# A change to a kernel

A Trainium2 kernel in Tile for eight cores. Each change is traced through the code before it is run; then its result is given, and at the end why.

## The inputs

From the reference program:

~~~python
D_MODEL = 1024
BATCH = 1
SEQ = 256
DEPTH = 1
D_RNN = 1024
RNN_BLOCKS = 8
RNN_BW = D_RNN // RNN_BLOCKS
CONV_W = 4
LRU_C = 8.0
N_HEADS = 8
HEAD_DIM = 128
D_ATTN = N_HEADS * HEAD_DIM
MOBA_BLOCK = 256
MOBA_TOPK = 3
Q_CHUNK = 32
N_BRANCH = 2
D_FF = 2816
FFN_CONV_W = 3
D_IN = 2 * D_RNN + 3 * D_ATTN + N_BRANCH * D_MODEL
EPS = 1e-6
NEG = -1e30
kernel_name = "hybrid_rglru_moba_convffn_block"
_drawn_inputs = setup_float32
def setup_float32(seed: int = 0) -> dict:
    key = jax.random.key(0)
    ks = jax.random.split(key, 24)
    f32 = jnp.float32
    L = DEPTH
    def nrm(k, shape, scale):
        return jax.random.normal(k, shape, f32) * scale
    a0 = jax.random.uniform(ks[9], (L, D_RNN), f32, 0.9, 0.999)
    s0 = a0 ** (1.0 / LRU_C)
    lru_lambda = jnp.log(s0) - jnp.log1p(-s0)
    return {
        "x": jax.random.normal(ks[0], (BATCH, SEQ, D_MODEL), f32),
        "norm1_g": 1.0 + nrm(ks[1], (L, D_MODEL), 0.02),
        "w_in": nrm(ks[2], (L, D_MODEL, D_IN), D_MODEL ** -0.5),
        "conv_w": nrm(ks[3], (L, CONV_W, D_RNN), CONV_W ** -0.5),
        "conv_b": nrm(ks[4], (L, D_RNN), 0.01),
        "w_r": nrm(ks[5], (L, RNN_BLOCKS, RNN_BW, RNN_BW), RNN_BW ** -0.5),
        "b_r": nrm(ks[6], (L, RNN_BLOCKS, RNN_BW), 0.01),
        "w_i": nrm(ks[7], (L, RNN_BLOCKS, RNN_BW, RNN_BW), RNN_BW ** -0.5),
        "b_i": nrm(ks[8], (L, RNN_BLOCKS, RNN_BW), 0.01),
        "lru_lambda": lru_lambda,
        "q_norm_g": 1.0 + nrm(ks[10], (L, HEAD_DIM), 0.02),
        "k_norm_g": 1.0 + nrm(ks[11], (L, HEAD_DIM), 0.02),
        "w_proj_rnn": nrm(ks[12], (L, D_RNN, D_MODEL), D_RNN ** -0.5),
        "w_proj_attn": nrm(ks[13], (L, D_ATTN, D_MODEL), D_ATTN ** -0.5),
        "w_out": nrm(ks[14], (L, D_MODEL, D_MODEL), D_MODEL ** -0.5),
        "norm2_g": 1.0 + nrm(ks[15], (L, D_MODEL), 0.02),
        "w_up": nrm(ks[16], (L, D_MODEL, D_FF), D_MODEL ** -0.5),
        "w_gate": nrm(ks[17], (L, D_MODEL, D_FF), D_MODEL ** -0.5),
        "ffn_conv_w": nrm(ks[18], (L, FFN_CONV_W, D_FF), FFN_CONV_W ** -0.5),
        "ffn_conv_b": nrm(ks[19], (L, D_FF), 0.01),
        "w_down": nrm(ks[20], (L, D_FF, D_MODEL), D_FF ** -0.5),
    }
def setup_float32(seed=0):
    import zlib
    import numpy as np
    out = dict(_drawn_inputs(seed))
    spreads = {}
    factors = {'norm1_g': 7.048,
     'conv_b': 3.859,
     'b_r': 47.921,
     'b_i': 42.222,
     'q_norm_g': 8.0,
     'k_norm_g': 8.0,
     'norm2_g': 15.332,
     'ffn_conv_b': 43.837}
    for name, (base, spread) in spreads.items():
        noise = np.random.default_rng([zlib.crc32(name.encode()), seed]).standard_normal(out[name].shape)
        drawn = base * np.exp(spread * noise) if base else spread * noise
        out[name] = __import__('jax').numpy.asarray(drawn.astype(out[name].dtype))
    for name, factor in factors.items():
        out[name] = (out[name] * factor).astype(out[name].dtype)
    return out
def setup_inputs():
    return {k: jnp.asarray(v).astype(jnp.bfloat16) for k, v in setup_float32(0).items()}
~~~

## The kernel

This version passes the check below.

~~~python
from concourse import mybir
import concourse.bass as bass
from concourse.masks import make_identity
BF = mybir.dt.bfloat16
F32 = mybir.dt.float32
A = mybir.AluOpType
AF = mybir.ActivationFunctionType
X = mybir.AxisListType.X
C8 = ("core_a", "core_b", "hbm")
EPS = 1e-6
NEG = -1e30
def input_shard_spec():
    return {
        "conv_w": (None, None, C8), "conv_b": (None, C8),
        "w_r": (None, C8, None, None), "b_r": (None, C8, None),
        "w_i": (None, C8, None, None), "b_i": (None, C8, None),
        "lru_lambda": (None, C8), "norm2_g": (None, C8),
        "w_proj_rnn": (None, None, C8), "w_proj_attn": (None, None, C8), "w_out": (None, None, C8),
        "w_up": (None, None, C8), "w_gate": (None, None, C8),
        "ffn_conv_w": (None, None, C8), "ffn_conv_b": (None, C8),
        "w_down": (None, C8, None),
    }
def kernel(tc, ins, outs):
    nc = tc.nc
    ET = mybir.EngineType
    V, S, G, T = nc.vector, nc.scalar, nc.gpsimd, nc.tensor
    FT = [128, 128, 96]
    H = [slice(0, 128), slice(128, 256)]
    Q = [slice(q * 64, q * 64 + 64) for q in range(4)]
    def after(inst, *earlier):
        for e in earlier:
            tc.add_manual_dep(inst.ins, e.ins.name,
                              mybir.DependencyInfo(mybir.DependencyClass.Sync, mybir.DependencyReason.DATA),
                              reason="paced load")
    with tc.sbuf_pool(name="sb", bufs=1) as sb, tc.psum_pool(name="ps", bufs=1) as ps, \
            tc.manual_schedule(engines={ET.PE, ET.DVE, ET.Activation, ET.Pool}):
        n_mm = [0]
        def pt(shape, dt=F32, tag="mm", bufs=5):
            n_mm[0] += 1
            return ps.tile(shape, dt, name=f"{tag}{n_mm[0]}", tag=tag, bufs=bufs)
        def tpt(shape, dt=BF):
            return pt(shape, dt, "tp", 2)
        def st(shape, dt, name):
            return sb.tile(shape, dt, name=name)
        warm = ps.tile([128, 512], F32, name="warm")
        n_w = [0]
        def heat(src, n, cols):
            for _ in range(n):
                T.matmul(warm[:, 0:cols], lhsT=src[:, 0:128], rhs=src[:, 0:cols], start=True, stop=True)
        hot = st([128, 512], BF, "hot")
        V.memset(hot[:], 0.0)
        cst = st([128, 4], F32, "cst")
        V.memset(cst[:, 0:1], 1e-30)
        V.memset(cst[:, 1:2], -1.3862943611198906)
        V.memset(cst[:, 2:3], EPS)
        V.memset(cst[:, 3:4], 0.0)
        S.preload_act_table_set("natural_log_exp_and_others")
        oG = [st([128, 8, 128], BF, f"oG{h}") for h in range(2)]
        xt = [st([128, 1024], BF, f"xt{t}") for t in range(2)]
        nc.sync.dma_start(out=xt[0][:], in_=ins["x"][0, 0:128, :])
        pid = nc.sync.partition_id()
        pid_t = T.partition_id()
        S.dma_start(out=xt[1][:], in_=ins["x"][0, 128:256, :])
        def col(ap):
            return ap.rearrange("(c o) -> c o", o=1)
        pcl = st([128, 1], BF, "pcl")
        S.dma_start(out=pcl[:], in_=col(ins["lru_lambda"][0]))
        g1 = st([128, 8], BF, "g1")
        S.dma_start(out=g1[:], in_=ins["norm1_g"][0].rearrange("(p k) -> p k", k=8))
        w_in = ins["w_in"]
        def w_seg(seg, name):
            t = st([128, 8, 128], BF, name)
            nc.sync.dma_start(
                out=t[:], in_=w_in[0, :, bass.ds(pid * 128 + seg * 1024, 128)].rearrange("(p k) c -> p k c", k=8))
            return t
        wxr = w_seg(0, "wxr")
        pcc = st([128, 5], BF, "pcc")
        nc.sync.dma_start(out=pcc[:, 0:4], in_=ins["conv_w"][0].rearrange("k c -> c k"), allow_slow_non_contiguous=True)
        nc.sync.dma_start(out=pcc[:, 4:5], in_=col(ins["conv_b"][0]))
        wgr = w_seg(1, "wgr")
        wr = st([128, 128], BF, "wr")
        wi = st([128, 128], BF, "wi")
        nc.sync.dma_start(out=wr[:], in_=ins["w_r"][0, 0])
        nc.sync.dma_start(out=wi[:], in_=ins["w_i"][0, 0])
        wk = w_seg(3, "wk")
        wq = w_seg(2, "wq")
        wv = w_seg(4, "wv")
        wg0 = w_seg(5, "wg0")
        wg1 = w_seg(6, "wg1")
        fcp = st([4, 352], BF, "fcp")
        nc.sync.dma_start(out=fcp[0:3, :], in_=ins["ffn_conv_w"][0])
        nc.sync.dma_start(out=fcp[3:4, :], in_=ins["ffn_conv_b"][:, :])
        def w_proj(k):
            t = st([128, 8, 128], BF, k)
            d = nc.sync.dma_start(out=t[:], in_=ins[k][0].rearrange("(p k) c -> p k c", k=8))
            return t, d
        wa, _ = w_proj("w_proj_attn")
        wp, _ = w_proj("w_proj_rnn")
        wo, _ = w_proj("w_out")
        wu = st([128, 8, 352], BF, "wu")
        wg = st([128, 8, 352], BF, "wg")
        ld_f = []
        for w, k in ((wu, "w_up"), (wg, "w_gate")):
            src = ins[k][0].rearrange("(k p) c -> p k c", p=128)
            for j in range(4):
                ld_f.append(nc.sync.dma_start(out=w[:, j * 2:j * 2 + 2, :], in_=src[:, j * 2:j * 2 + 2, :]))
        wd, ld_d = [], []
        for f in range(3):
            w = st([FT[f], 1024], BF, f"wd{f}")
            ld_d.append(nc.sync.dma_start(out=w[:], in_=ins["w_down"][0, f * 128:f * 128 + FT[f], :]))
            wd.append(w)
        idb = st([128, 128], BF, "idb")
        make_identity(nc, idb[:])
        pcb = st([128, 2], BF, "pcb")
        pcn = st([128, 3], BF, "pcn")
        G.dma_start(out=pcn[:, 0:1], in_=col(ins["k_norm_g"][0]))
        G.dma_start(out=pcb[:, 0:1], in_=col(ins["b_r"][0, 0]))
        G.dma_start(out=pcb[:, 1:2], in_=col(ins["b_i"][0, 0]))
        G.dma_start(out=pcn[:, 1:2], in_=col(ins["q_norm_g"][0]))
        G.dma_start(out=pcn[:, 2:3], in_=col(ins["norm2_g"][0]))
        mask = st([128, 256], F32, "mask")
        G.memset(mask[:], 0.0)
        G.affine_select(out=mask[:, 128:256], in_=mask[:, 128:256], compare_op=A.is_ge, fill=NEG, base=0,
                        pattern=[[-1, 128]], channel_multiplier=1)
        mhalf = st([128, 2], F32, "mhalf")
        V.memset(mhalf[:], -0.5)
        onesm = st([128, 128], BF, "onesm")
        V.memset(onesm[:], 1.0 / 128)
        onesc = st([128, 1], BF, "onesc")
        V.memset(onesc[:], 1.0)
        xrp = st([128, 259], BF, "xrp")
        V.memset(xrp[:, 0:3], 0.0)
        upp = st([128, 3, 258], BF, "upp")
        V.memset(upp[:, :, 0:2], 0.0)
        heat(hot, 3, 512)
        idf = st([128, 128], F32, "idf")
        V.tensor_copy(out=idf[:], in_=idb[:])
        g1f = st([128, 8], F32, "g1f")
        V.tensor_copy(out=g1f[:], in_=g1[:])
        lam = st([128, 1], F32, "lam")
        V.tensor_copy(out=lam[:], in_=pcl[:])
        xT = st([128, 8, 256], BF, "xT")
        tps = [pt([128, 2, 256], BF) for b in range(4)]
        for t in range(2):
            xv = xt[t][:].rearrange("p (d k) -> p d k", k=8)
            for k in range(8):
                T.transpose(tps[k // 2][:, k % 2, H[t]], xv[:, :, k], idb[:])
        ss = st([128, 2], F32, "ss")
        junk = st([128, 1024], BF, "junk")
        ss2 = st([128, 2], F32, "ss2")
        rs = st([128, 2], F32, "rs")
        eb = st([128, 2], F32, "eb")
        sp = st([128, 8], F32, "sp")
        def xT_evac(k, e):
            src = tps[k // 2][:, k % 2, :]
            if e == "s":
                S.activation(xT[:, k, :], src, AF.Copy, scale=g1f[:, k:k + 1])
            else:
                V.tensor_scalar(out=xT[:, k, :], in0=src, scalar1=g1f[:, k:k + 1], scalar2=None, op0=A.mult)
        def rms_stats():
            S.activation(rs[:], ss[:], AF.Ln, scale=1.0 / 1024, bias=cst[:, 2:3])
            S.activation(rs[:], rs[:], AF.Exp, scale=-0.5)
        S.activation(junk[:], xt[0][:], AF.Square, accum_out=ss[:, 0:1])
        S.activation(junk[:, 0:512], xt[1][:, 0:512], AF.Square, accum_out=ss2[:, 0:1])
        V.tensor_tensor_reduce(out=junk[:, 512:1024], in0=xt[1][:, 512:1024], in1=xt[1][:, 512:1024], scale=1.0, scalar=0.0,
                               op0=A.mult, op1=A.add, accum_out=ss2[:, 1:2])
        V.tensor_add(out=ss[:, 1:2], in0=ss2[:, 0:1], in1=ss2[:, 1:2])
        rms_stats()
        for k in range(6):
            xT_evac(k, "v")
        xT_evac(6, "s")
        xT_evac(7, "s")
        S.activation(sp[:, 0:1], lam[:], AF.Abs)
        S.activation(sp[:, 1:2], sp[:, 0:1], AF.Exp, scale=-1.0)
        pc = st([128, 5], F32, "pc")
        V.tensor_copy(out=pc[:], in_=pcc[:])
        V.tensor_scalar(out=sp[:, 2:3], in0=sp[:, 1:2], scalar1=1.0, scalar2=None, op0=A.add)
        dg = st([128, 4, 128], BF, "dg")
        for j in range(3):
            V.tensor_scalar(out=dg[:, j, :], in0=idb[:], scalar1=pc[:, j:j + 1], scalar2=None, op0=A.mult)
        hb = st([128, 2], F32, "hb")
        c1 = st([128, 1], F32, "c1")
        pn = st([128, 3], F32, "pn")
        yaG = [st([128, 8, 128], BF, f"yaG{h}") for h in range(2)]
        ybG = [st([128, 8, 128], BF, f"ybG{h}") for h in range(2)]
        mgG = [st([128, 8, 64], BF, f"mgG{q}") for q in range(4)]
        x2G = [st([128, 2, 8, 64], BF, f"x2G{h}") for h in range(2)]
        sqG = st([128, 8, 2], F32, "sqG")
        rsG = [[st([128, 8, 64], BF, f"rsG{h}{c}") for c in range(2)] for h in range(2)]
        shared = yaG + ybG + mgG + x2G + [sqG] + rsG[0] + rsG[1] + oG
        with tc.collective(replica_groups=[list(range(8))], sems=20, shared_outs=[s[:] for s in shared]) as cc:
            n_s = [0]
            def send(dst, src, **kw):
                sem = cc.sems[n_s[0]]
                n_s[0] += 1
                n = cc.remote_dma_broadcast_einops(dst, src, remote_sem=sem, **kw)
                cc.wait_inc(sem, n, acquire=[dst])
            GK = dict(repeat="R (i k) f -> S (R i) k f", sizes=dict(k=8))
            GP = dict(repeat="R p f -> S p R f")
            def chan_major(w, p, ks=range(8)):
                for k in ks:
                    T.matmul(p[:], lhsT=w[:, k, :], rhs=xT[:, k, :], start=(k == 0), stop=(k == 7))
            pxr = pt([128, 256])
            rbp = pt([128, 256])
            for t in range(2):
                T.matmul(rbp[:, H[t]], lhsT=rs[:, t:t + 1].to_broadcast([128, 128]), rhs=idf[:], start=True, stop=True)
            rb = st([128, 256], F32, "rb")
            S.activation(rb[:], rbp[:], AF.Copy)
            S.activation(sp[:, 3:4], sp[:, 2:3], AF.Ln)
            S.preload_act_table_set("exp_and_others")
            chan_major(wxr, pxr)
            V.tensor_mul(out=xrp[:, 3:259], in0=pxr[:], in1=rb[:])
            V.tensor_scalar(out=dg[:, 3, :], in0=idb[:], scalar1=pc[:, 3:4], scalar2=None, op0=A.mult)
            V.scalar_tensor_tensor(out=sp[:, 4:5], in0=sp[:, 2:3], scalar=-1.0, in1=sp[:, 1:2], op0=A.add, op1=A.subtract)
            V.tensor_scalar(out=sp[:, 7:8], in0=lam[:], scalar1=-1.0, scalar2=0.0, op0=A.mult, op1=A.max)
            V.tensor_scalar(out=hb[:], in0=pcb[:], scalar1=0.5, scalar2=None, op0=A.mult)
            heat(hot, 1, 512)
            pgr = pt([128, 256])
            chan_major(wgr, pgr, range(3))
            pxa = pt([128, 256])
            for j in range(4):
                T.matmul(pxa[:], lhsT=dg[:, j, :], rhs=xrp[:, j:j + 256], start=(j == 0), stop=(j == 3))
            chan_major(wgr, pgr, range(3, 8))
            xab = st([128, 256], BF, "xab")
            V.tensor_scalar(out=xab[:], in0=pxa[:], scalar1=pc[:, 4:5], scalar2=None, op0=A.add)
            pr_ = pt([128, 256])
            T.matmul(pr_[:], lhsT=wr[:], rhs=xab[:], start=True, stop=True)
            pi_ = pt([128, 256])
            T.matmul(pi_[:], lhsT=wi[:], rhs=xab[:], start=True, stop=True)
            V.scalar_tensor_tensor(out=sp[:, 5:6], in0=sp[:, 3:4], scalar=sp[:, 4:5], in1=sp[:, 7:8], op0=A.subtract, op1=A.add)
            V.tensor_scalar(out=c1[:], in0=sp[:, 5:6], scalar1=-4.0, scalar2=None, op0=A.mult)
            V.tensor_copy(out=pn[:], in_=pcn[:])
            V.tensor_scalar(out=eb[:], in0=ss[:], scalar1=EPS / 1024, scalar2=EPS * EPS, op0=A.mult, op1=A.add)
            gr = st([128, 256], F32, "gr")
            V.tensor_mul(out=gr[:], in0=pgr[:], in1=rb[:])
            thr = st([128, 256], F32, "thr")
            S.activation(thr[:], pr_[:], AF.Tanh, bias=hb[:, 0:1], scale=0.5)
            gs = st([128, 256], F32, "gs")
            S.activation(gs[:], gr[:], AF.Square, scale=0.044715 ** 0.5)
            ar = st([128, 256], F32, "ar")
            S.activation(ar[:], thr[:], AF.Exp, bias=c1[:], scale=c1[:])
            tl = st([128, 256], F32, "tl")
            S.activation(tl[:], thr[:], AF.Tanh, bias=c1[:], scale=c1[:])
            thi = st([128, 256], F32, "thi")
            S.activation(thi[:], pi_[:], AF.Tanh, bias=hb[:, 1:2], scale=0.5)
            V.scalar_tensor_tensor(out=gs[:], in0=gs[:], scalar=1.0, in1=gr[:], op0=A.add, op1=A.mult)
            tg = st([128, 256], F32, "tg")
            S.activation(tg[:], gs[:], AF.Tanh, scale=0.7978845608028654)
            S.preload_act_table_set("natural_log_exp_and_others")
            a2 = st([128, 256], F32, "a2")
            G.tensor_mul(out=a2[:], in0=ar[:], in1=ar[:])
            pk = pt([128, 256])
            chan_major(wk, pk)
            kb = st([128, 256], BF, "kb")
            V.tensor_copy(out=kb[:], in_=pk[:])
            ksq = st([128, 256], BF, "ksq")
            V.tensor_mul(out=ksq[:], in0=kb[:], in1=kb[:])
            pq = pt([128, 256])
            chan_major(wq, pq, range(4))
            pks = tpt([128, 2], F32)
            for t in range(2):
                T.matmul(pks[:, t:t + 1], lhsT=ksq[:, H[t]], rhs=onesc[:], start=(t == 0), stop=(t == 1))
            chan_major(wq, pq, range(4, 8))
            heat(hot, 2, 512)
            rk = st([128, 2], F32, "rk")
            V.scalar_tensor_tensor(out=rk[:], in0=eb[:], scalar=128.0, in1=pks[:], op0=A.mult, op1=A.add)
            m2 = st([128, 256], F32, "m2")
            V.scalar_tensor_tensor(out=m2[:], in0=a2[:], scalar=1.0, in1=tl[:], op0=A.add, op1=A.mult)
            G.tensor_tensor(out=rk[:], in0=rk[:], in1=mhalf[:], op=A.pow)
            ix = st([128, 256], F32, "ix")
            G.tensor_scalar(out=ix[:], in0=thi[:], scalar1=1.0, scalar2=None, op0=A.add)
            G.tensor_mul(out=ix[:], in0=ix[:], in1=xab[:])
            prk = tpt([128, 256], F32)
            for t in range(2):
                T.matmul(prk[:, H[t]], lhsT=rk[:, t:t + 1].to_broadcast([128, 128]), rhs=idf[:], start=True, stop=True)
            qb = st([128, 256], BF, "qb")
            V.tensor_copy(out=qb[:], in_=pq[:])
            qsq = st([128, 256], BF, "qsq")
            V.tensor_mul(out=qsq[:], in0=qb[:], in1=qb[:])
            qT = st([128, 256], BF, "qT")
            V.tensor_scalar(out=qT[:], in0=qb[:], scalar1=pn[:, 1:2], scalar2=128 ** 0.5, op0=A.mult, op1=A.mult)
            V.scalar_tensor_tensor(out=gr[:], in0=tg[:], scalar=1.0, in1=gr[:], op0=A.add, op1=A.mult)
            pqs = tpt([128, 2], F32)
            for t in range(2):
                T.matmul(pqs[:, t:t + 1], lhsT=qsq[:, H[t]], rhs=onesc[:], start=(t == 0), stop=(t == 1))
            kT = st([128, 256], BF, "kT")
            V.scalar_tensor_tensor(out=kT[:], in0=kb[:], scalar=pn[:, 0:1], in1=prk[:], op0=A.mult, op1=A.mult)
            rqs = st([128, 2], F32, "rqs")
            V.scalar_tensor_tensor(out=rqs[:], in0=eb[:], scalar=128.0, in1=pqs[:], op0=A.mult, op1=A.add)
            heat(hot, 3, 512)
            psc = []
            for t in range(2):
                n = 128 * (t + 1)
                p = pt([128, 256])
                T.matmul(p[:, 0:n], lhsT=qT[:, H[t]], rhs=kT[:, 0:n], start=True, stop=True)
                psc.append(p)
            sm = st([128, 8], F32, "sm")
            pv = pt([128, 2, 128])
            for t in range(2):
                for k in range(8):
                    T.matmul(pv[:, t, :], lhsT=xT[:, k, H[t]], rhs=wv[:, k, :], start=(k == 0), stop=(k == 7))
            vv = st([128, 2, 128], BF, "vv")
            smk, pes = [], []
            for t in range(2):
                n = 128 * (t + 1)
                z = st([128, 256], F32, f"smk{t}")
                V.tensor_tensor_reduce(out=z[:, 0:n], in0=psc[t][:, 0:n], in1=mask[:, 256 - n:256], scale=1.0,
                                       scalar=-3e38, op0=A.add, op1=A.max, accum_out=sm[:, t:t + 1])
                smk.append(z)
            mu = st([128, 256], F32, "mu")
            S.activation(mu[:], m2[:], AF.Ln, scale=-1.0, bias=cst[:, 0:1])
            S.activation(mu[:], mu[:], AF.Exp, scale=0.5, bias=cst[:, 1:2])
            S.activation(rqs[:], rqs[:], AF.Ln)
            S.activation(rqs[:], rqs[:], AF.Exp, scale=-0.5)
            V.scalar_tensor_tensor(out=sm[:, 2:3], in0=sm[:, 0:1], scalar=-1.0, in1=rqs[:, 0:1], op0=A.mult, op1=A.mult)
            G.tensor_mul(out=ix[:], in0=ix[:], in1=mu[:])
            hh = st([128, 256], F32, "hh")
            V.tensor_tensor_scan(out=hh[:], data0=ar[:], data1=ix[:], initial=0.0, op0=A.mult, op1=A.add)
            V.scalar_tensor_tensor(out=sm[:, 3:4], in0=sm[:, 1:2], scalar=-1.0, in1=rqs[:, 1:2], op0=A.mult, op1=A.mult)
            for t in range(2):
                n = 128 * (t + 1)
                pe = st([128, 256], BF, f"pe{t}")
                S.activation(pe[:, 0:n], smk[t][:, 0:n], AF.Exp, bias=sm[:, 2 + t:3 + t], scale=rqs[:, t:t + 1],
                             accum_out=sm[:, 4 + t:5 + t])
                pes.append(pe)
            for t in range(2):
                S.activation(vv[:, t, :], pv[:, t, :], AF.Copy, scale=rs[:, t:t + 1])
            ya = [st([128, 128], BF, f"ya{h}") for h in range(2)]
            yb = [st([128, 128], BF, f"yb{h}") for h in range(2)]
            tpp = [tpt([128, 2, 128]) for t in range(2)]
            prT = [st([128, 2, 128], BF, f"prT{t}") for t in range(2)]
            py = [pt([128, 128]) for t in range(2)]
            pgb = [pt([128, 256]) for j in range(2)]
            def normalize(t):
                n = 128 * (t + 1)
                V.reciprocal(sm[:, 6 + t:7 + t], sm[:, 4 + t:5 + t])
                V.tensor_scalar(out=pes[t][:, 0:n], in0=pes[t][:, 0:n], scalar1=sm[:, 6 + t:7 + t], scalar2=None, op0=A.mult)
                for b in range(t + 1):
                    T.transpose(tpp[t][:, b, :], pes[t][:, H[b]], idb[:])
            def attn(t):
                V.tensor_copy(out=prT[t][:, 0:t + 1, :], in_=tpp[t][:, 0:t + 1, :])
                for b in range(t + 1):
                    T.matmul(py[t][:], lhsT=vv[:, b, :], rhs=prT[t][:, b, :], start=(b == 0), stop=(b == t))
            def attn_out(t):
                i = V.tensor_copy(out=yb[t][:], in_=py[t][:])
                send(ybG[t][:], yb[t][:], **GK)
                return i
            def gated_lru(h):
                V.tensor_mul(out=ya[h][:], in0=hh[:, H[h]], in1=gr[:, H[h]])
                send(yaG[h][:], ya[h][:], **GK)
            S.preload_act_table_set("gelu_apprx_tanh_and_others")
            chan_major(wg0, pgb[0])
            gated_lru(0)
            normalize(0)
            gated_lru(1)
            normalize(1)
            chan_major(wg1, pgb[1], range(1))
            attn(0)
            chan_major(wg1, pgb[1], range(1, 3))
            attn(1)
            attn_out(0)
            chan_major(wg1, pgb[1], range(3, 8))
            th = []
            def branch_gate(j):
                g = st([128, 256], F32, f"gb{j}")
                V.tensor_mul(out=g[:], in0=pgb[j][:], in1=rb[:])
                S.activation(g[:], g[:], AF.Tanh, scale=0.5)
                th.append(g)
            i_y = attn_out(1)
            after(ld_f[0], i_y)
            after(ld_f[1], i_y)
            branch_gate(0)
            branch_gate(1)
            x2b = [st([128, 128], BF, f"x2b{h}") for h in range(2)]
            m0 = st([128, 256], F32, "m0")
            m1 = [st([128, 64], F32, f"m1{q}") for q in range(4)]
            mgb = [st([128, 64], BF, f"mgb{q}") for q in range(4)]
            def proj_rnn(h):
                pa = pt([128, 128])
                for k in range(8):
                    T.matmul(pa[:], lhsT=wp[:, k, :], rhs=yaG[h][:, k, :], start=(k == 0), stop=(k == 7))
                V.scalar_tensor_tensor(out=m0[:, H[h]], in0=th[0][:, H[h]], scalar=1.0, in1=pa[:], op0=A.add, op1=A.mult)
            def merge(qs):
                for q in qs:
                    pb = pt([128, 64])
                    for k in range(8):
                        T.matmul(pb[:], lhsT=wa[:, k, :], rhs=ybG[q // 2][:, k, q % 2 * 64:q % 2 * 64 + 64],
                                 start=(k == 0), stop=(k == 7))
                    V.scalar_tensor_tensor(out=m1[q][:], in0=th[1][:, Q[q]], scalar=1.0, in1=pb[:], op0=A.add, op1=A.mult)
                for q in qs:
                    i = V.tensor_add(out=mgb[q][:], in0=m1[q][:], in1=m0[:, Q[q]])
                    send(mgG[q][:], mgb[q][:], **GK)
                return i
            proj_rnn(0)
            merge((0, 1))
            proj_rnn(1)
            i_mg = merge((2, 3))
            after(ld_f[2], i_mg)
            fT = tpt([128, 3, 4])
            for f in range(3):
                n = FT[f]
                T.transpose(fT[0:n, f, :], fcp[:, f * 128:f * 128 + n], idb[0:4, 0:4])
            txc = tpt([128, 256])
            for t in range(2):
                T.transpose(txc[:, H[t]], xt[t][:, bass.ds(pid_t * 128, 128)], idb[:])
            xcT = st([128, 256], F32, "xcT")
            S.activation(xcT[:], txc[:], AF.Copy)
            xg2 = st([128, 256], F32, "xg2")
            S.activation(xg2[:], xcT[:], AF.Copy, scale=pn[:, 2:3])
            fc = st([128, 3, 4], F32, "fc")
            V.tensor_copy(out=fc[:, 0:2, :], in_=fT[:, 0:2, :])
            V.tensor_copy(out=fc[0:96, 2, :], in_=fT[0:96, 2, :])
            hg = st([128, 1], F32, "hg")
            V.tensor_scalar(out=hg[:], in0=pn[:, 2:3], scalar1=0.5, scalar2=None, op0=A.mult)
            heat(hot, 2, 512)
            fdg = st([128, 3, 3, 128], BF, "fdg")
            def mk_fdg(f):
                n = FT[f]
                for j in range(3):
                    V.tensor_scalar(out=fdg[0:n, f, j, :], in0=idb[0:n, :], scalar1=fc[0:n, f, j:j + 1], scalar2=None, op0=A.mult)
            x2q = [st([128, 128], BF, f"x2q{h}") for h in range(2)]
            for q in range(4):
                h, hq = q // 2, slice(q % 2 * 64, q % 2 * 64 + 64)
                pw = pt([128, 64])
                for k in range(8):
                    T.matmul(pw[:], lhsT=wo[:, k, :], rhs=mgG[q][:, k, :], start=(k == 0), stop=(k == 7))
                xg = st([128, 64], BF, f"x2g{q}")
                i_x2 = V.scalar_tensor_tensor(out=xg[:], in0=pw[:], scalar=hg[:], in1=xg2[:, Q[q]], op0=A.mult, op1=A.add)
                send(x2G[h][:, q % 2, :, :], xg[:], **GP)
                V.scalar_tensor_tensor(out=x2b[h][:, hq], in0=pw[:], scalar=0.5, in1=xcT[:, Q[q]], op0=A.mult, op1=A.add)
                if q % 2:
                    S.activation(x2q[h][:], x2b[h][:], AF.Square)
            for d in ld_f[3:] + ld_d:
                after(d, i_x2)
            heat(hot, 3, 512)
            psq = tpt([128, 2], F32)
            sq = st([128, 2], F32, "sq")
            def mean_squares():
                for h in range(2):
                    T.matmul(psq[:, h:h + 1], lhsT=x2q[h][:], rhs=onesc[:], start=(h == 0), stop=(h == 1))
                V.tensor_copy(out=sq[:], in_=psq[:])
                send(sqG[:], sq[:], **GP)
            rs2 = st([128, 2], F32, "rs2")
            rb2 = []
            rhl = st([128, 4], BF, "rhl")
            def rms2():
                V.tensor_reduce(out=rs2[:], in_=sqG[:].rearrange("p r o -> p o r"), axis=X, op=A.add)
                V.tensor_scalar(out=rs2[:], in0=rs2[:], scalar1=1.0 / 1024, scalar2=EPS, op0=A.mult, op1=A.add)
                G.tensor_tensor(out=rs2[:], in0=rs2[:], in1=mhalf[:], op=A.pow)
                V.tensor_copy(out=rhl[:, 0:2], in_=rs2[:])
                V.tensor_sub(out=rhl[:, 2:4], in0=rs2[:], in1=rhl[:, 0:2])
            def rms2b():
                rp = tpt([128, 256], F32)
                for h in range(2):
                    for j in range(2):
                        T.matmul(rp[:, H[h]], lhsT=rhl[:, 2 * j + h:2 * j + h + 1].to_broadcast([128, 128]), rhs=idb[:],
                                 start=(j == 0), stop=(j == 1))
                r = st([128, 256], F32, "rb2")
                S.activation(r[:], rp[:], AF.Copy)
                for h in range(2):
                    rb2.append(r[:, H[h]])
            def ffn_mm(w, h, ks=range(8), p=None, qs=None):
                if p is None:
                    p = pt([128, 3, 128])
                for k in ks:
                    for f in (0, 2, 1):
                        n = FT[f]
                        if qs is None:
                            o, r = p[0:n, f, :], x2G[h][:, :, k, :]
                        else:
                            o, r = p[0:n, f, qs * 64:qs * 64 + 64], x2G[h][:, qs, k, :]
                        T.matmul(o, lhsT=w[:, k, f * 128:f * 128 + n], rhs=r,
                                 start=(k == 0 and f == 0 and not qs), stop=(k == 7 and f == 1))
                return p
            def up_scale(h):
                V.tensor_mul(out=upp[:, 0:2, 2 + h * 128:130 + h * 128], in0=pu[h][:, 0:2, :],
                             in1=rb2[h].unsqueeze(1).to_broadcast([128, 2, 128]))
                V.tensor_mul(out=upp[0:96, 2, 2 + h * 128:130 + h * 128], in0=pu[h][0:96, 2, :], in1=rb2[h][0:96, :])
            def conv(h):
                pcv = pt([128, 3, 128])
                for f in (0, 2, 1):
                    n = FT[f]
                    for j in range(3):
                        T.matmul(pcv[0:n, f, :], lhsT=fdg[0:n, f, j, 0:n], rhs=upp[0:n, f, h * 128 + j:h * 128 + j + 128],
                                 start=(f == 0 and j == 0), stop=(f == 1 and j == 2))
                return pcv
            def gelu(h):
                ge = st([128, 3, 128], BF, f"ge{h}")
                for f in range(3):
                    n = FT[f]
                    S.activation(ge[0:n, f, :], pcv[h][0:n, f, :], AF.Gelu_apprx_tanh, bias=fc[0:n, f, 3:4])
                return ge
            def gated(h):
                a = st([128, 3, 128], BF, f"act{h}")
                V.tensor_mul(out=a[:, 0:2, :], in0=ge[h][:, 0:2, :], in1=pg[h][:, 0:2, :])
                V.tensor_mul(out=a[0:96, 2, :], in0=ge[h][0:96, 2, :], in1=pg[h][0:96, 2, :])
                return a
            def sc_evac(eng, dst, src, h):
                if eng is S:
                    S.activation(dst, src, AF.Copy, scale=rs2[:, h:h + 1])
                else:
                    V.tensor_scalar(out=dst, in0=src, scalar1=rs2[:, h:h + 1], scalar2=None, op0=A.mult)
            def down(h, c, parts):
                ob = st([128, 8, 64], BF, f"ob{h}{c}")
                m = 8 // parts
                for g in range(parts):
                    p = pt([128, m, 64])
                    for f in range(3):
                        n = FT[f]
                        T.matmul(p[:], lhsT=act[h][0:n, f, :],
                                 rhs=wd[f][:].rearrange("p (s c) -> p s c", s=8)[:, g * m:g * m + m, c * 64:c * 64 + 64],
                                 start=(f == 0), stop=(f == 2))
                    sc_evac(S if (g + c) % 2 == 0 else V, ob[:, g * m:g * m + m, :], p[:], h)
                send(rsG[h][c][:], ob[:], rearrange="R p S f -> S p R f")
            def total(h, cs):
                n = 64 * len(cs)
                po = pt([128, n])
                for j, c in enumerate(cs):
                    o = po[:, j * 64:j * 64 + 64]
                    T.matmul(o, lhsT=x2b[h][:], rhs=idb[:, c * 64:c * 64 + 64], start=True, stop=False)
                    for r in range(8):
                        T.matmul(o, lhsT=idb[:], rhs=rsG[h][c][:, r, :], start=False, stop=(r == 7))
                fin = st([128, n], BF, f"fin{h}{cs[0]}")
                V.tensor_copy(out=fin[:], in_=po[:])
                send(oG[h][:, :, cs[0] * 64:cs[0] * 64 + n], fin[:], **GP)
            pu, pg, pcv, ge, act = [], [], [], [], []
            pu.append(ffn_mm(wu, 0, range(4), qs=0))
            mean_squares()
            for f in range(3):
                mk_fdg(f)
            rms2()
            ffn_mm(wu, 0, range(4), pu[0], qs=1)
            ffn_mm(wu, 0, range(4, 6), pu[0])
            pu.append(ffn_mm(wu, 1, range(6)))
            for h in range(2):
                ffn_mm(wu, h, range(6, 8), pu[h])
            pg.append(ffn_mm(wg, 0, range(6)))
            rms2b()
            up_scale(0)
            up_scale(1)
            ffn_mm(wg, 0, range(6, 8), pg[0])
            pg.append(ffn_mm(wg, 1, range(4)))
            pcv.append(conv(0))
            ge.append(gelu(0))
            act.append(gated(0))
            pcv.append(conv(1))
            ge.append(gelu(1))
            ffn_mm(wg, 1, range(4, 8), pg[1])
            act.append(gated(1))
            down(0, 0, 2)
            down(0, 1, 2)
            down(1, 0, 2)
            down(1, 1, 4)
            total(0, (0, 1))
            total(1, (0,))
            total(1, (1,))
        for h in range(2):
            (nc.sync if h == 0 else S).dma_start(out=outs[0][0, H[h], :], in_=oG[h][:].rearrange("p r c -> p (r c)"))
~~~

## The check

Each version is built for the chip and then run in the instruction-level simulator with its race detector on. The run must end, and the outputs must be finite and agree with the reference within bounds. A version can fail by a data race, a semaphore race, a deadlock, NaN or inf, wrong values, a read of memory that it has not written, or a refusal by the build. The simulator fills memory that was never written with NaN and refuses most reads of bytes that still belong to an earlier tile. Tile gives a tile its slot at its first write; tiles of one tag take their slots in the order in which the code first writes them, while other ready work may be reordered; a deadlock over slots is found when the kernel is built.

## Change 1, to the kernel above

~~~diff
--- before.py
+++ after.py
@@ -77,13 +77,13 @@
         pcc = st([128, 5], BF, "pcc")
         nc.sync.dma_start(out=pcc[:, 0:4], in_=ins["conv_w"][0].rearrange("k c -> c k"), allow_slow_non_contiguous=True)
         nc.sync.dma_start(out=pcc[:, 4:5], in_=col(ins["conv_b"][0]))
-        wgr = w_seg(1, "wgr")
+        wk = w_seg(3, "wk")
         wr = st([128, 128], BF, "wr")
         wi = st([128, 128], BF, "wi")
         nc.sync.dma_start(out=wr[:], in_=ins["w_r"][0, 0])
         nc.sync.dma_start(out=wi[:], in_=ins["w_i"][0, 0])
-        wk = w_seg(3, "wk")
         wq = w_seg(2, "wq")
+        wgr = w_seg(1, "wgr")
         wv = w_seg(4, "wv")
         wg0 = w_seg(5, "wg0")
         wg1 = w_seg(6, "wg1")
@@ -96,7 +96,7 @@
             return t, d
         wa, _ = w_proj("w_proj_attn")
         wp, _ = w_proj("w_proj_rnn")
-        wo, _ = w_proj("w_out")
+        wo, ld_wo = w_proj("w_out")
         wu = st([128, 8, 352], BF, "wu")
         wg = st([128, 8, 352], BF, "wg")
         ld_f = []
@@ -215,12 +215,12 @@
             V.tensor_scalar(out=sp[:, 7:8], in0=lam[:], scalar1=-1.0, scalar2=0.0, op0=A.mult, op1=A.max)
             V.tensor_scalar(out=hb[:], in0=pcb[:], scalar1=0.5, scalar2=None, op0=A.mult)
             heat(hot, 1, 512)
-            pgr = pt([128, 256])
-            chan_major(wgr, pgr, range(3))
+            pk = pt([128, 256])
+            chan_major(wk, pk, range(4))
             pxa = pt([128, 256])
             for j in range(4):
                 T.matmul(pxa[:], lhsT=dg[:, j, :], rhs=xrp[:, j:j + 256], start=(j == 0), stop=(j == 3))
-            chan_major(wgr, pgr, range(3, 8))
+            chan_major(wk, pk, range(4, 8))
             xab = st([128, 256], BF, "xab")
             V.tensor_scalar(out=xab[:], in0=pxa[:], scalar1=pc[:, 4:5], scalar2=None, op0=A.add)
             pr_ = pt([128, 256])
@@ -228,66 +228,58 @@
             pi_ = pt([128, 256])
             T.matmul(pi_[:], lhsT=wi[:], rhs=xab[:], start=True, stop=True)
             V.scalar_tensor_tensor(out=sp[:, 5:6], in0=sp[:, 3:4], scalar=sp[:, 4:5], in1=sp[:, 7:8], op0=A.subtract, op1=A.add)
+            V.tensor_copy(out=pn[:], in_=pcn[:])
             V.tensor_scalar(out=c1[:], in0=sp[:, 5:6], scalar1=-4.0, scalar2=None, op0=A.mult)
-            V.tensor_copy(out=pn[:], in_=pcn[:])
+            kb = st([128, 256], BF, "kb")
+            V.tensor_copy(out=kb[:], in_=pk[:])
             V.tensor_scalar(out=eb[:], in0=ss[:], scalar1=EPS / 1024, scalar2=EPS * EPS, op0=A.mult, op1=A.add)
-            gr = st([128, 256], F32, "gr")
-            V.tensor_mul(out=gr[:], in0=pgr[:], in1=rb[:])
+            ksq = st([128, 256], BF, "ksq")
+            V.tensor_mul(out=ksq[:], in0=kb[:], in1=kb[:])
             thr = st([128, 256], F32, "thr")
             S.activation(thr[:], pr_[:], AF.Tanh, bias=hb[:, 0:1], scale=0.5)
-            gs = st([128, 256], F32, "gs")
-            S.activation(gs[:], gr[:], AF.Square, scale=0.044715 ** 0.5)
             ar = st([128, 256], F32, "ar")
             S.activation(ar[:], thr[:], AF.Exp, bias=c1[:], scale=c1[:])
             tl = st([128, 256], F32, "tl")
             S.activation(tl[:], thr[:], AF.Tanh, bias=c1[:], scale=c1[:])
+            a2 = st([128, 256], F32, "a2")
+            S.activation(a2[:], ar[:], AF.Square)
             thi = st([128, 256], F32, "thi")
             S.activation(thi[:], pi_[:], AF.Tanh, bias=hb[:, 1:2], scale=0.5)
-            V.scalar_tensor_tensor(out=gs[:], in0=gs[:], scalar=1.0, in1=gr[:], op0=A.add, op1=A.mult)
-            tg = st([128, 256], F32, "tg")
-            S.activation(tg[:], gs[:], AF.Tanh, scale=0.7978845608028654)
-            S.preload_act_table_set("natural_log_exp_and_others")
-            a2 = st([128, 256], F32, "a2")
-            G.tensor_mul(out=a2[:], in0=ar[:], in1=ar[:])
-            pk = pt([128, 256])
-            chan_major(wk, pk)
-            kb = st([128, 256], BF, "kb")
-            V.tensor_copy(out=kb[:], in_=pk[:])
-            ksq = st([128, 256], BF, "ksq")
-            V.tensor_mul(out=ksq[:], in0=kb[:], in1=kb[:])
             pq = pt([128, 256])
-            chan_major(wq, pq, range(4))
+            chan_major(wq, pq, range(3))
             pks = tpt([128, 2], F32)
             for t in range(2):
                 T.matmul(pks[:, t:t + 1], lhsT=ksq[:, H[t]], rhs=onesc[:], start=(t == 0), stop=(t == 1))
-            chan_major(wq, pq, range(4, 8))
-            heat(hot, 2, 512)
+            chan_major(wq, pq, range(3, 8))
             rk = st([128, 2], F32, "rk")
             V.scalar_tensor_tensor(out=rk[:], in0=eb[:], scalar=128.0, in1=pks[:], op0=A.mult, op1=A.add)
-            m2 = st([128, 256], F32, "m2")
-            V.scalar_tensor_tensor(out=m2[:], in0=a2[:], scalar=1.0, in1=tl[:], op0=A.add, op1=A.mult)
             G.tensor_tensor(out=rk[:], in0=rk[:], in1=mhalf[:], op=A.pow)
-            ix = st([128, 256], F32, "ix")
-            G.tensor_scalar(out=ix[:], in0=thi[:], scalar1=1.0, scalar2=None, op0=A.add)
-            G.tensor_mul(out=ix[:], in0=ix[:], in1=xab[:])
-            prk = tpt([128, 256], F32)
-            for t in range(2):
-                T.matmul(prk[:, H[t]], lhsT=rk[:, t:t + 1].to_broadcast([128, 128]), rhs=idf[:], start=True, stop=True)
             qb = st([128, 256], BF, "qb")
             V.tensor_copy(out=qb[:], in_=pq[:])
             qsq = st([128, 256], BF, "qsq")
             V.tensor_mul(out=qsq[:], in0=qb[:], in1=qb[:])
             qT = st([128, 256], BF, "qT")
             V.tensor_scalar(out=qT[:], in0=qb[:], scalar1=pn[:, 1:2], scalar2=128 ** 0.5, op0=A.mult, op1=A.mult)
-            V.scalar_tensor_tensor(out=gr[:], in0=tg[:], scalar=1.0, in1=gr[:], op0=A.add, op1=A.mult)
+            m2 = st([128, 256], F32, "m2")
+            V.scalar_tensor_tensor(out=m2[:], in0=a2[:], scalar=1.0, in1=tl[:], op0=A.add, op1=A.mult)
+            pgr = pt([128, 256])
+            chan_major(wgr, pgr, range(3))
             pqs = tpt([128, 2], F32)
             for t in range(2):
                 T.matmul(pqs[:, t:t + 1], lhsT=qsq[:, H[t]], rhs=onesc[:], start=(t == 0), stop=(t == 1))
+            prk = tpt([128, 256], F32)
+            for t in range(2):
+                T.matmul(prk[:, H[t]], lhsT=rk[:, t:t + 1].to_broadcast([128, 128]), rhs=idf[:], start=True, stop=True)
+            chan_major(wgr, pgr, range(3, 8))
+            rqs = st([128, 2], F32, "rqs")
+            V.scalar_tensor_tensor(out=rqs[:], in0=eb[:], scalar=128.0, in1=pqs[:], op0=A.mult, op1=A.add)
+            G.tensor_tensor(out=rqs[:], in0=rqs[:], in1=mhalf[:], op=A.pow)
+            mu = st([128, 256], F32, "mu")
+            G.tensor_scalar(out=mu[:], in0=m2[:], scalar1=-0.0625, scalar2=0.5, op0=A.mult, op1=A.pow)
             kT = st([128, 256], BF, "kT")
             V.scalar_tensor_tensor(out=kT[:], in0=kb[:], scalar=pn[:, 0:1], in1=prk[:], op0=A.mult, op1=A.mult)
-            rqs = st([128, 2], F32, "rqs")
-            V.scalar_tensor_tensor(out=rqs[:], in0=eb[:], scalar=128.0, in1=pqs[:], op0=A.mult, op1=A.add)
-            heat(hot, 3, 512)
+            ix = st([128, 256], F32, "ix")
+            V.scalar_tensor_tensor(out=ix[:], in0=thi[:], scalar=1.0, in1=xab[:], op0=A.add, op1=A.mult)
             psc = []
             for t in range(2):
                 n = 128 * (t + 1)
@@ -299,6 +291,10 @@
             for t in range(2):
                 for k in range(8):
                     T.matmul(pv[:, t, :], lhsT=xT[:, k, H[t]], rhs=wv[:, k, :], start=(k == 0), stop=(k == 7))
+            gr = st([128, 256], F32, "gr")
+            V.tensor_mul(out=gr[:], in0=pgr[:], in1=rb[:])
+            gs = st([128, 256], F32, "gs")
+            S.activation(gs[:], gr[:], AF.Square, scale=0.044715 ** 0.5)
             vv = st([128, 2, 128], BF, "vv")
             smk, pes = [], []
             for t in range(2):
@@ -307,22 +303,20 @@
                 V.tensor_tensor_reduce(out=z[:, 0:n], in0=psc[t][:, 0:n], in1=mask[:, 256 - n:256], scale=1.0,
                                        scalar=-3e38, op0=A.add, op1=A.max, accum_out=sm[:, t:t + 1])
                 smk.append(z)
-            mu = st([128, 256], F32, "mu")
-            S.activation(mu[:], m2[:], AF.Ln, scale=-1.0, bias=cst[:, 0:1])
-            S.activation(mu[:], mu[:], AF.Exp, scale=0.5, bias=cst[:, 1:2])
-            S.activation(rqs[:], rqs[:], AF.Ln)
-            S.activation(rqs[:], rqs[:], AF.Exp, scale=-0.5)
-            V.scalar_tensor_tensor(out=sm[:, 2:3], in0=sm[:, 0:1], scalar=-1.0, in1=rqs[:, 0:1], op0=A.mult, op1=A.mult)
-            G.tensor_mul(out=ix[:], in0=ix[:], in1=mu[:])
-            hh = st([128, 256], F32, "hh")
-            V.tensor_tensor_scan(out=hh[:], data0=ar[:], data1=ix[:], initial=0.0, op0=A.mult, op1=A.add)
-            V.scalar_tensor_tensor(out=sm[:, 3:4], in0=sm[:, 1:2], scalar=-1.0, in1=rqs[:, 1:2], op0=A.mult, op1=A.mult)
+            V.scalar_tensor_tensor(out=gs[:], in0=gs[:], scalar=1.0, in1=gr[:], op0=A.add, op1=A.mult)
+            tg = st([128, 256], F32, "tg")
+            S.activation(tg[:], gs[:], AF.Tanh, scale=0.7978845608028654)
+            V.scalar_tensor_tensor(out=sm[:, 2:4], in0=sm[:, 0:2], scalar=-1.0, in1=rqs[:], op0=A.mult, op1=A.mult)
             for t in range(2):
                 n = 128 * (t + 1)
                 pe = st([128, 256], BF, f"pe{t}")
                 S.activation(pe[:, 0:n], smk[t][:, 0:n], AF.Exp, bias=sm[:, 2 + t:3 + t], scale=rqs[:, t:t + 1],
                              accum_out=sm[:, 4 + t:5 + t])
                 pes.append(pe)
+            V.tensor_mul(out=ix[:], in0=ix[:], in1=mu[:])
+            hh = st([128, 256], F32, "hh")
+            V.tensor_tensor_scan(out=hh[:], data0=ar[:], data1=ix[:], initial=0.0, op0=A.mult, op1=A.add)
+            V.scalar_tensor_tensor(out=gr[:], in0=tg[:], scalar=1.0, in1=gr[:], op0=A.add, op1=A.mult)
             for t in range(2):
                 S.activation(vv[:, t, :], pv[:, t, :], AF.Copy, scale=rs[:, t:t + 1])
             ya = [st([128, 128], BF, f"ya{h}") for h in range(2)]
@@ -367,8 +361,8 @@
                 S.activation(g[:], g[:], AF.Tanh, scale=0.5)
                 th.append(g)
             i_y = attn_out(1)
+            after(ld_wo, i_y)
             after(ld_f[0], i_y)
-            after(ld_f[1], i_y)
             branch_gate(0)
             branch_gate(1)
             x2b = [st([128, 128], BF, f"x2b{h}") for h in range(2)]
@@ -395,6 +389,7 @@
             merge((0, 1))
             proj_rnn(1)
             i_mg = merge((2, 3))
+            after(ld_f[1], i_mg)
             after(ld_f[2], i_mg)
             fT = tpt([128, 3, 4])
             for f in range(3):
~~~

### Trace

**Step 1. The hunks.**
- Loads: `wk` is issued before `wr`/`wi` on the sync queue, and `wgr` after `wq`. `w_proj("w_out")` now keeps its DMA handle as `ld_wo`.
- The `pk` product takes the early position that `pgr` had, split 4 and 4 around `pxa`.
- `kb`, `ksq` and `pn` move. `a2` becomes a ScalarE Square. The second `natural_log_exp_and_others` preload and two `heat` calls go.
- `pq` splits 3 and 5. `pgr` comes after it, split around `pqs` and `prk`, whose "tp" order swaps.
- `rqs` and `mu` are computed on Pool with `pow`; `ix` moves to VectorE.
- `gr`, `gs`, `tg` come later. The two one-column negations merge into `sm[:, 2:4]`.
- `ld_wo` waits on `i_y`, and `ld_f[1]` on `i_mg` instead of `i_y`.

**Step 2. Loads.** Does any matmul read a weight under the wrong segment? The calls still pair `w_seg(3, "wk")`, `w_seg(1, "wgr")` and `w_seg(2, "wq")`. Each has its own named tile, written whole, so a tracked dependency holds each matmul until its data has landed.

**Step 3. The "mm" slots, five of them.** First writes in code order: `tps[0..3]`, `rbp`, `pxr`, `pk`, `pxa`, `pr_`, `pi_`, `pq`, `pgr`, `psc[0]`, `psc[1]`, `pv`, `pgb[0]`, `pgb[1]`, `py[0]`, `py[1]`. (`rbp` precedes `pxr`, since its matmuls are written first.)

Who frees each one?
- `pq` needs the `xrp` multiply to have read `pxr`.
- `pgr` needs `xab` to have read `pxa`.
- `psc[0]`, `psc[1]`, `pv` and `pgb[0]` take the slots that `kb`, `thr`, `thi` and `qb` free.
- `pgb[1]` needs `gr`'s multiply; `py` needs the two `smk` reductions.

Every one of these readers waits only on PE work written before the slot's next owner. For instance, `gr` waits for `chan_major(wgr, pgr, range(3, 8))`, which precedes `pgb[1]`. No cycle.

**Step 4. The "tp" slots, two.** `pks` 0, `pqs` 1, `prk` 0, `tpp[0]` 1, `tpp[1]` 0. `prk` waits for VectorE's `rk` read of `pks`, and also for Pool's `pow` on `rk`. That VectorE instruction is ahead of `qb`, `qsq`, `qT`, `m2`. `tpp[0]` waits for the `rqs` read of `pqs`, and `tpp[1]` for `kT`. All lie before `normalize`.

**Step 5. Engine orders under the manual schedule.** Can VectorE and PE block each other? PE order: `pq` k 0–2, `pks`, `pq` 3–7, `pgr` 0–2, `pqs`, `prk`, `pgr` 3–7, `psc`, `pv`. VectorE: `kb`, `eb`, `ksq`, `rk`, `qb`, `qsq`, `qT`, `m2`, `rqs`, `kT`, `ix`, `gr`, the `smk` pair, `gs`, `sm`, `ix`, scan, `gr`.
`pks` needs `ksq`; `pqs` needs `qsq`, which needs only `pq`; `prk` needs Pool after `rk`; `psc` needs `kT`. All run forward.
`m2` waits on ScalarE's `a2`, and ScalarE's chain `thr`, `ar`, `tl`, `a2` waits on `hb`, `c1` and `pr_`, all earlier. ScalarE then runs `thi`, `gs`, `tg`, `pe`. VectorE's in-place `gs` waits on ScalarE's Square, whose input `gr` is earlier on VectorE. The last `gr` waits on `tg`. Closed without a cycle.

**Step 6. Interleaved accumulation.** The PSUM page warns that a `first_mm` clears a whole bank over its quadrants. `pgr` stays open while `pqs` and `prk` start groups, and `pk` while `pxa` does. Each is a separate live tile, padded to a bank, so none shares a bank. In `pks` and `pqs` the second column starts with `start=False` onto bits that the first column's start cleared, so it overwrites. `prk` never accumulates between halves.

**Step 7. Activation tables.** The active set after `S.preload_act_table_set("exp_and_others")` must serve everything up to the gelu preload. That is Tanh, Exp, Square, Copy. The only Ln uses after it were on `mu` and `rqs`, and both are gone; `sp[:, 3:4]`'s Ln precedes the preload. The ScalarE page places tanh beside exp in that set, and the passing code's `gs` Square ran under it.

**Step 8. The `mu` algebra.** Old: exp(0.5·ln(−m2 + 1e-30) − 1.38629), that is 0.25·sqrt(−m2). New: (−0.0625·m2)^0.5, also 0.25·sqrt(−m2). Could the base be negative, giving NaN? With z = c1·(1 + thr), `ar` = e^z, and `tl` = tanh z, so m2 = (a²+1)·tanh z = a²−1. `c1` is −4 times a softplus of about 1e-4 to 1.3e-2, hence negative. `thr` is tanh of half of a gate logit. `b_r` has spread about 0.48; `thr` is a tanh and does not go below −1, so z is not above 0. m2 is not positive, of order 1e-3. Dropping the 1e-30 changes nothing visible.

**Step 9. `rqs`, `sm`, `ix`.** `mhalf` is `[128, 2]` holding −0.5, matching `rqs` `[128, 2]`; power −0.5 equals exp(−0.5·ln). The merged `sm[:, 2:4]` is −`sm[:, 0:2]`·`rqs`, column for column, after both reductions wrote columns 0 and 1. `ix` is (thi+1)·xab, then times `mu`, as before. The scan follows the second write.

**Step 10. Operand legality.** Pool's new instructions read `rqs`, `mhalf`, `m2`, all SBUF; no PSUM. `pow` on Pool is used by `rk`. A two-operation `tensor_scalar` with mult and then pow by immediates is a new form on Pool; the Trainium skill does not say whether it is refused, and both halves appear separately on that engine. `kT`, `rqs` and `rk` have one PSUM input each; `gr` reads `pgr` from PSUM and `rb` from SBUF. All inputs start at partition 0, so the quadrant hang cannot arise.

**Step 11. Paced loads.** Does `wo` held until `i_y` starve something that `i_y` needs? `wo` is first read by `pw`, after `merge((2, 3))`; `i_y` is VectorE's copy of `py[1]`, needing `wv`, `wq`, `wk`, `wg0`, `wg1`. These loads, and `wa` and `wp` needed for `i_mg`, precede `wo` in code. `ld_f[1]` holds `wu` rows k 2–3, first read by `ffn_mm(wu, 0, ...)` after `i_x2`, hence after `i_mg`. `ld_f[3:]` already waits longer. The edges run forward in data order. How sends are placed on queues lies in unprinted code.

**Step 12. Weighing.** Removed `heat` calls write only `warm`, which nobody reads. No fault has been found. The riskiest new access is Pool's `mu` with `op1=A.pow`: its sign is closed by `bias=c1[:], scale=c1[:]` on `tl`, and a remaining small doubt is the builder's view of that form. The forecast is a pass.

Verdict before the run: it passes the check (chance of passing: 87 in 100).

### Result

The version was refused by the build.

~~~text
AssertionError: tensor_scalar on nc.gpsimd: op0=mult and op1=pow must each be one of bypass, add, subtract, mult, max, min, is_equal, is_gt, is_ge, is_le, is_lt, the Pool engine's TENSOR_SCALAR op set (neuron-cc: NCC_IXCG966 "Instruction engine check failed (Pool)"; a bit-vector op pair is a Vector-engine-only form there, NCC_IBIR766). not_equal and the bit-vector ops run on nc.vector.tensor_scalar; divide, pow, mod and abs_max on neither engine's tensor_scalar
~~~

## Trying a fix

The message refuses a `tensor_scalar` on `nc.gpsimd` with op0=mult and op1=pow: pow is outside the Pool op set that it lists. The only such call is the change's `G.tensor_scalar(out=mu[:], in0=m2[:], scalar1=-0.0625, scalar2=0.5, op0=A.mult, op1=A.pow)`. Step 10 left that form open. VectorE is no way out, since the message excludes pow from its `tensor_scalar` too. A repair has to supply (-0.0625·m2)^0.5 by accepted forms: a Pool `tensor_scalar` with mult alone, then a Pool `tensor_tensor` with `op=A.pow`, as the passing kernel does for `rk`. Its exponent must cover `[128, 256]`, whereas `mhalf` is `[128, 2]` and holds -0.5, so a tile of 0.5 is needed. Returning to Ln and Exp would bring back a table switch, such as the preload that the change removed. The other printed pow calls are already `tensor_tensor`.

~~~diff
--- before.py
+++ after.py
@@ -125,4 +125,6 @@
         mhalf = st([128, 2], F32, "mhalf")
         V.memset(mhalf[:], -0.5)
+        phalf = st([128, 256], F32, "phalf")
+        V.memset(phalf[:], 0.5)
         onesm = st([128, 128], BF, "onesm")
         V.memset(onesm[:], 1.0 / 128)
@@ -276,5 +278,6 @@
             G.tensor_tensor(out=rqs[:], in0=rqs[:], in1=mhalf[:], op=A.pow)
             mu = st([128, 256], F32, "mu")
-            G.tensor_scalar(out=mu[:], in0=m2[:], scalar1=-0.0625, scalar2=0.5, op0=A.mult, op1=A.pow)
+            G.tensor_scalar(out=mu[:], in0=m2[:], scalar1=-0.0625, scalar2=None, op0=A.mult)
+            G.tensor_tensor(out=mu[:], in0=mu[:], in1=phalf[:], op=A.pow)
             kT = st([128, 256], BF, "kT")
             V.scalar_tensor_tensor(out=kT[:], in0=kb[:], scalar=pn[:, 0:1], in1=prk[:], op0=A.mult, op1=A.mult)
~~~

Both Pool forms appear in the passing kernel: `ix` used a one-operation `tensor_scalar`, and `rk` an in-place `tensor_tensor` pow. Their operands are float32 in SBUF with equal shapes. `phalf` adds 1 KiB per partition, far within the space, and is written once before its reader. The base stays nonnegative because `tl` is not positive, so the root is finite. No slot or engine cycle arises. What remains is a second fault that the refusal hid, in the reordered products or paced loads. Chance of passing: 90 in 100.

The patched version passed the check.

The run confirms that the build accepts `mu` as a Pool mult followed by a Pool `tensor_tensor` pow, and that values and orderings pass; the patched version was not run on a chip. The patch cures the fault. It gives up the single-instruction `mu`, adding a second Pool pass and the `phalf` tile. The earlier `ix` is a precedent for the one-operation form, though with `op0=A.add`, not mult. No other place needs mending.

## Why change 1 failed

The deciding rule comes from the build's message: an operation is legal only in the instruction form that the engine allows it in, and Pool's `tensor_scalar` form has no power. Before the change, `mu` came from Ln and Exp on ScalarE, and Pool's powers, such as the one on `rk`, used a tensor as the exponent, so these lines never met the rule.

On a chip. The build refuses this version, so no program exists and nothing reaches a chip.

The trace in hindsight. Step 10 went wrong. It picked out the right instruction, called it a new form, and then leaned on "both halves appear separately on that engine". The pow half appears only as `op=A.pow` in `G.tensor_tensor`, a different instruction, and the one Pool `tensor_scalar` in the earlier kernel used `op0=A.add`. No other printed `tensor_scalar` on any engine used pow, and that gap should have counted as an open risk instead of support. The printed code shows the gap, while the operation list itself first appears in the message.

Step 12 then named this access the riskiest but spent its argument on the sign of the base, which concerns NaN and not legality, and left the builder's view of the form as only a small doubt.

Step 8's algebra holds for the patched version, which computes the same expression in two instructions. Its size for `m2` is wrong: with `thr` near 0, its own softplus range puts −m2 between about 1e-3 and 1e-1, so 1e-3 is only the low end. The sign, on which the NaN argument rests, stands.

Step 3's order of first writes and its finding of no cycle are consistent with the code, and the patched version keeps them. Step 6 is right about `prk`: each half is a group of one matmul with `start=True, stop=True`.

To carry over. When a change moves arithmetic to Pool or VectorE, check each operation against the instruction form that carries it: pow accepted in `tensor_tensor` says nothing about pow in `tensor_scalar`, which the message excludes on both engines, and an unproved form should lower the forecast.
